# A change to a kernel

A Trainium2 kernel in Tile for eight cores. Each change is traced through the code before it is run; then its result is given, and at the end why.

## The inputs

From the reference program:

~~~python
D_MODEL = 1024
BATCH = 1
SEQ = 512
DEPTH = 1
MIX_WIDTH = 512
RG_BLOCKS = 8
RG_BLOCK = MIX_WIDTH // RG_BLOCKS
RG_C = 8.0
CONV_WIDTH = 4
SB_HEADS = 8
SB_HEAD_DIM = MIX_WIDTH // SB_HEADS
Q_BLOCK = 128
HG_HEADS = 4
HG_KEY_DIM = MIX_WIDTH // HG_HEADS
HG_VAL_DIM = MIX_WIDTH // HG_HEADS
HG_CHUNK = 64
D_FF = 4 * D_MODEL
N_BRANCH = 3
N_NORMS = 4
EPS = 1e-6
LB_FLOOR = 1e-30
IN_WIDTHS = (MIX_WIDTH,) * 8 + (D_MODEL,) * 3
D_IN = 8 * MIX_WIDTH + 3 * D_MODEL
kernel_name = "hybrid_rglru_stickbreak_hgrn2_trunk"
_drawn_inputs = setup_float32
def setup_float32(seed: int = 0) -> dict:
    key = jax.random.key(0)
    ks = jax.random.split(key, 20)
    f32 = jnp.float32
    nrm = lambda k, s: jax.random.normal(k, s, f32)
    x = nrm(ks[0], (BATCH, SEQ, D_MODEL))
    ln_gains = 1.0 + 0.02 * nrm(ks[1], (DEPTH, N_NORMS, D_MODEL))
    w_in = nrm(ks[2], (DEPTH, D_MODEL, D_IN)) * D_MODEL ** -0.5
    conv_w = nrm(ks[3], (DEPTH, CONV_WIDTH, MIX_WIDTH)) * CONV_WIDTH ** -0.5
    conv_b = 0.01 * nrm(ks[4], (DEPTH, MIX_WIDTH))
    rg_w_a = nrm(ks[5], (DEPTH, RG_BLOCKS, RG_BLOCK, RG_BLOCK)) * RG_BLOCK ** -0.5
    rg_b_a = 0.01 * nrm(ks[6], (DEPTH, MIX_WIDTH))
    rg_w_x = nrm(ks[7], (DEPTH, RG_BLOCKS, RG_BLOCK, RG_BLOCK)) * RG_BLOCK ** -0.5
    rg_b_x = 0.01 * nrm(ks[8], (DEPTH, MIX_WIDTH))
    u = jax.random.uniform(ks[9], (DEPTH, MIX_WIDTH), f32, minval=0.9, maxval=0.999)
    p = u ** (1.0 / RG_C)
    rg_lambda = jnp.log(p) - jnp.log1p(-p)
    lb_logits = 0.1 * nrm(ks[10], (DEPTH, MIX_WIDTH))
    hgrn_norm = 1.0 + 0.02 * nrm(ks[11], (DEPTH, HG_VAL_DIM))
    w_branch = nrm(ks[12], (DEPTH, N_BRANCH, MIX_WIDTH, D_MODEL)) * MIX_WIDTH ** -0.5
    w_out = nrm(ks[13], (DEPTH, D_MODEL, D_MODEL)) * D_MODEL ** -0.5
    w_up = nrm(ks[14], (DEPTH, D_MODEL, D_FF)) * D_MODEL ** -0.5
    w_down = nrm(ks[15], (DEPTH, D_FF, D_MODEL)) * D_FF ** -0.5
    return {"x": x, "ln_gains": ln_gains, "w_in": w_in, "conv_w": conv_w, "conv_b": conv_b,
            "rg_w_a": rg_w_a, "rg_b_a": rg_b_a, "rg_w_x": rg_w_x, "rg_b_x": rg_b_x,
            "rg_lambda": rg_lambda, "lb_logits": lb_logits, "hgrn_norm": hgrn_norm,
            "w_branch": w_branch, "w_out": w_out, "w_up": w_up, "w_down": w_down}
def setup_float32(seed=0):
    import zlib
    import numpy as np
    out = dict(_drawn_inputs(seed))
    spreads = {}
    factors = {}
    for name, (base, spread) in spreads.items():
        noise = np.random.default_rng([zlib.crc32(name.encode()), seed]).standard_normal(out[name].shape)
        drawn = base * np.exp(spread * noise) if base else spread * noise
        out[name] = __import__('jax').numpy.asarray(drawn.astype(out[name].dtype))
    for name, factor in factors.items():
        out[name] = (out[name] * factor).astype(out[name].dtype)
    return out
def setup_inputs():
    return {k: jnp.asarray(v).astype(jnp.bfloat16) for k, v in setup_float32(0).items()}
~~~

## The kernel

This version passes the check below.

~~~python
import math
from concourse import mybir
import concourse.bass as bass
from concourse.masks import make_identity
bf = mybir.dt.bfloat16
f32 = mybir.dt.float32
AF = mybir.ActivationFunctionType
ALU = mybir.AluOpType
G8 = [list(range(8))]
ALLC = ("core_a", "core_b", "hbm")
def input_shard_spec():
    return {
        "w_up": (None, None, ALLC),
        "w_down": (None, ALLC, None),
        "conv_w": (None, None, ALLC),
        "conv_b": (None, ALLC),
        "rg_w_a": (None, ALLC, None, None),
        "rg_w_x": (None, ALLC, None, None),
        "rg_b_a": (None, ALLC),
        "rg_b_x": (None, ALLC),
        "rg_lambda": (None, ALLC),
        "hgrn_norm": (None, "hbm"),
    }
def kernel(tc, ins, outs):
    nc = tc.nc
    out = outs[0]
    ds = bass.ds
    V, S, P, T = nc.vector, nc.scalar, nc.gpsimd, nc.tensor
    x = ins["x"][0]
    w_in = ins["w_in"][0]
    with tc.sbuf_pool(name="sb", bufs=1) as sb, tc.psum_pool(name="ps", bufs=7) as pp, \
            tc.psum_pool(name="acc", bufs=1) as pa, \
            tc.manual_schedule(engines={mybir.EngineType.PE, mybir.EngineType.Activation, mybir.EngineType.Pool, mybir.EngineType.DVE}):
        def ps(shape, dt=f32):
            return pp.tile(shape, dt, name="bank")
        xb = [sb.tile([128, 1024], bf, name=f"xin{b}") for b in range(4)]
        lam = sb.tile([128, 1], bf, name="lam")
        g0r = sb.tile([8, 128], bf, name="g0r")
        with nc.allow_non_contiguous_dma(reason="small per-channel vectors"):
            for h in range(2):
                nc.gpsimd.dma_start(out=lam[h * 64:(h + 1) * 64, :],
                                    in_=ins["rg_lambda"][0].rearrange("(p o) -> p o", o=1))
        nc.gpsimd.dma_start(out=g0r[:], in_=ins["ln_gains"][0, 0].rearrange("(k p) -> k p", p=128))
        for b in range(4):
            nc.sync.dma_start(out=xb[b][:], in_=x[b * 128:(b + 1) * 128, :])
        pid = nc.partition_id()
        win = sb.tile([128, 8, 1024], bf, name="win", tag="big16")
        head = pid // 2
        def wload(eng, c0, n, off):
            eng.dma_start(out=win[:, :, c0:c0 + n],
                          in_=w_in[:, ds(off, n)].rearrange("(k p) n -> p k n", p=128))
        cw = sb.tile([64, 4], bf, name="cw")
        cb = sb.tile([128, 1], bf, name="cb")
        bax = sb.tile([128, 2], bf, name="bax")
        hgn = sb.tile([128, 1], bf, name="hgn")
        wax = sb.tile([128, 128], bf, name="wax")
        wload(nc.sync, 0, 128, head * 128 + 2560)
        wload(nc.sync, 128, 128, head * 128 + 2048)
        cols = [(256, 1536), (320, 3072), (384, 512), (448, 1024), (512, 0), (576, 3584)]
        cols += [(640 + hc * 192 + c * 64, 4096 + c * 1024 + hc * 512) for hc in range(2) for c in range(3)]
        def col(src):
            return src.rearrange("(p o) -> p o", o=1)
        lo, hi = slice(0, 64), slice(64, 128)
        small_loads = [(cw[:], ins["conv_w"][0].rearrange("k p -> p k")), (cb[lo, :], col(ins["conv_b"][0])),
                       (cb[hi, :], col(ins["conv_b"][0]))]
        for h in (lo, hi):
            small_loads += [(wax[h, 0:64], ins["rg_w_a"][0, 0]), (wax[h, 64:128], ins["rg_w_x"][0, 0])]
        small_loads.append((hgn[hi, :], col(ins["hgrn_norm"][0])))
        for h in (lo, hi):
            small_loads += [(bax[h, 0:1], col(ins["rg_b_a"][0])), (bax[h, 1:2], col(ins["rg_b_x"][0]))]
        with nc.allow_non_contiguous_dma(reason="small per-channel vectors"):
            for (c0, off), (dst, src) in zip(cols, small_loads):
                wload(nc.sync, c0, 64, pid * 64 + off)
                nc.sync.dma_start(out=dst, in_=src)
        wb = sb.tile([128, 3, 4, 1024], bf, name="wb", tag="big24")
        wo = sb.tile([128, 8, 1024], bf, name="wo")
        xo = sb.tile([128, 512], bf, name="xo")
        gb = sb.tile([128, 2, 512], bf, name="gb")
        g3 = sb.tile([128, 256], bf, name="g3")
        def wbload(br):
            nc.sync.dma_start(out=wb[:, br], in_=ins["w_branch"][0, br].rearrange("(j p) n -> p j n", p=128))
        wbload(0)
        wbload(1)
        wbload(2)
        for h in range(2):
            nc.sync.dma_start(out=xo[h * 64:(h + 1) * 64, :], in_=x[ds(pid * 64, 64), h * 512:(h + 1) * 512])
            nc.sync.dma_start(out=gb[h * 64:(h + 1) * 64],
                              in_=ins["ln_gains"][0, 1:3, h * 512:(h + 1) * 512][None].to_broadcast([64, 2, 512]))
        for q in range(4):
            nc.sync.dma_start(out=g3[q * 32:(q + 1) * 32],
                              in_=ins["ln_gains"][0, 3:4, q * 256:(q + 1) * 256].to_broadcast([32, 256]))
        def woload(h):
            nc.sync.dma_start(out=wo[:, :, h * 512:(h + 1) * 512],
                              in_=ins["w_out"][0].rearrange("(k p) n -> p k n", p=128)[:, :, h * 512:(h + 1) * 512])
        woload(0)
        zerom = sb.tile([128, 512], bf, name="zerom")
        V.memset(zerom[:], 0.0)
        nhalf = sb.tile([128, 1], f32, name="nhalf")
        V.memset(nhalf[:], -0.5)
        euler = sb.tile([128, 1], f32, name="euler")
        V.memset(euler[:], math.exp(-1.0))
        ident = sb.tile([128, 128], bf, name="ident")
        make_identity(nc, ident[:])
        negm = sb.tile([128, 128], bf, name="negm")
        P.affine_select(out=negm[:], in_=zerom[:, 0:128], pattern=[[-1, 128]], compare_op=ALU.is_gt, fill=-1e30,
                        base=0, channel_multiplier=1)
        onesm = sb.tile([128, 128], bf, name="onesm")
        V.memset(onesm[:], 1.0)
        masks = sb.tile([128, 6, 32], bf, name="masks")
        V.memset(masks[0:32, 1:6, :], 0.0)
        A3 = sb.tile([128, 4, 128], bf, name="A3")
        V.memset(A3[:], 0.0)
        epst = sb.tile([128, 1], f32, name="epst")
        V.memset(epst[:], 1e-6)
        warm = ps([128, 512])
        for _ in range(10):
            T.matmul(warm[:], zerom[:, 0:128], zerom[:], start=True, stop=True)
        dsg = sb.tile([128, 1], f32, name="dsg")
        S.activation(out=dsg[:], in_=onesm[:, 0:1], func=AF.Ln)
        hT = sb.tile([128, 8, 512], bf, name="hT", tag="big8")
        fps = ps([128, 512])
        qps = ps([128, 512])
        vi = sb.tile([128, 4, 128], bf, name="vi")
        invs, tps = {}, {}
        g0f = sb.tile([128, 8], f32, name="g0f")
        g0p = ps([128, 8], bf)
        T.transpose(g0p[:], g0r[:], ident[0:8, 0:8])
        lamf = sb.tile([128, 1], f32, name="lamf")
        la = sb.tile([128, 1], f32, name="la")
        NA = 2
        def square(b):
            junk = sb.tile([128, 1024], bf, name="junk", bufs=2)
            ssq = sb.tile([128, 1], f32, name=f"ssq{b}")
            if b == 1:
                V.scalar_tensor_tensor(out=junk[:], in0=xb[b][:], scalar=1.0, in1=xb[b][:], op0=ALU.mult,
                                       op1=ALU.mult, accum_out=ssq[:])
            else:
                S.activation(out=junk[:], in_=xb[b][:], func=AF.Square, accum_out=ssq[:])
            inv = sb.tile([128, 1], f32, name=f"inv{b}")
            P.tensor_scalar(out=inv[:], in0=ssq[:], scalar1=1.0 / 1024, scalar2=1e-6, op0=ALU.mult, op1=ALU.add)
            P.tensor_tensor(out=inv[:], in0=inv[:], in1=nhalf[:], op=ALU.pow)
            invs[b] = inv
        def xscale(b):
            xs = sb.tile([128, 1024], bf, name="xs", bufs=2)
            V.tensor_scalar(out=xs[:], in0=xb[b][:], scalar1=invs[b][:], scalar2=None, op0=ALU.mult)
            tp = [ps([128, NA, 128], bf), ps([128, 8 - NA, 128], bf)]
            for k in range(8):
                T.transpose(tp[0][:, k, :] if k < NA else tp[1][:, k - NA, :], xs[:, k * 128:(k + 1) * 128], ident[:])
            tps[b] = tp
        def evac(b):
            t = slice(b * 128, (b + 1) * 128)
            for k in range(NA):
                S.activation(out=hT[:, k, t], in_=tps[b][0][:, k, :], func=AF.Copy, scale=g0f[:, k:k + 1])
            V.tensor_tensor(out=hT[:, NA:8, t], in0=tps[b][1][:],
                            in1=g0f[:, NA:8, None].to_broadcast([128, 8 - NA, 128]), op=ALU.mult)
        def fq(b, pst, c0):
            t = slice(b * 128, (b + 1) * 128)
            for k in range(8):
                T.matmul(pst[:, t], win[:, k, c0:c0 + 128], hT[:, k, t], start=(k == 0), stop=(k == 7))
        def vv(b):
            t = slice(b * 128, (b + 1) * 128)
            for k in range(8):
                T.matmul(vps[:, b, :], hT[:, k, t], win[:, k, 256:384], start=(k == 0), stop=(k == 7))
        def proj(c0):
            p_ = ps([128, 512])
            for k in range(8):
                T.matmul(p_[:], win[:, k, c0:c0 + 128], hT[:, k, :], start=(k == 0), stop=(k == 7))
            return p_
        square(0)
        square(1)
        square(2)
        xscale(0)
        V.tensor_copy(out=g0f[:], in_=g0p[:])
        xscale(1)
        evac(0)
        S.activation(out=la[:], in_=lam[:], func=AF.Abs)
        P.tensor_tensor(out=la[:], in0=euler[:], in1=la[:], op=ALU.pow)
        square(3)
        fq(0, fps, 0)
        xscale(2)
        evac(1)
        S.activation(out=la[:], in_=la[:], func=AF.Ln, bias=1.0)
        S.activation(out=dsg[:], in_=zerom[:, 0:1], func=AF.Sigmoid)
        fq(1, fps, 0)
        fq(0, qps, 128)
        xscale(3)
        evac(2)
        evac(3)
        V.tensor_copy(out=lamf[:], in_=lam[:])
        fq(1, qps, 128)
        fq(2, fps, 0)
        fq(2, qps, 128)
        fq(3, fps, 0)
        fq(3, qps, 128)
        P.tensor_copy(out=masks[0:32, 0, :], in_=ident[0:32, 0:32])
        for i in range(5):
            m = 1 << i
            v = masks[0:32, 1 + i, :].rearrange("p (n two m) -> p n two m", two=2, m=m)[:, :, 1, :]
            o = onesm[0:32, 0:32].rearrange("p (n two m) -> p n two m", two=2, m=m)[:, :, 1, :]
            n = 32 // (2 * m)
            P.affine_select(out=v, in_=o, pattern=[[-2 * m, n], [0, m]], compare_op=ALU.is_ge, fill=0.0,
                            base=0, channel_multiplier=1)
            P.affine_select(out=v, in_=v, pattern=[[2 * m, n], [0, m]], compare_op=ALU.is_gt, fill=0.0,
                            base=m, channel_multiplier=-1)
        for q in range(1, 4):
            P.tensor_copy(out=masks[q * 32:(q + 1) * 32], in_=masks[0:32])
        sf = sb.tile([128, 512], f32, name="sf")
        S.activation(out=sf[:], in_=fps[:], func=AF.Sigmoid)
        kk = sb.tile([128, 512], bf, name="kk")
        S.activation(out=kk[:], in_=fps[:], func=AF.Sigmoid, scale=-1.0)
        sq = sb.tile([128, 512], bf, name="sq")
        S.activation(out=sq[:], in_=qps[:], func=AF.Sigmoid)
        Es = {1: sb.tile([128, 512], f32, name="E1")}
        V.tensor_scalar(out=Es[1][:], in0=sf[:], scalar1=1e-30, scalar2=None, op0=ALU.add)
        for m in (1, 2, 4, 8, 16, 32, 64):
            Es[2 * m] = sb.tile([128, 256 // m], f32, name=f"E{2 * m}")
            Ev = Es[m][:].rearrange("p (n two) -> p n two", two=2)
            V.tensor_tensor(out=Es[2 * m][:], in0=Ev[:, :, 0], in1=Ev[:, :, 1], op=ALU.mult)
        qq = sb.tile([128, 512], bf, name="qq")
        V.tensor_tensor(out=qq[:], in0=qps[:], in1=sq[:], op=ALU.mult)
        Qr = sb.tile([128, 512], f32, name="Qr")
        V.tensor_tensor(out=Qr[:], in0=qq[:], in1=Es[1][:], op=ALU.mult)
        Kr = sb.tile([128, 512], f32, name="Kr")
        P.tensor_copy(out=Kr[:], in_=kk[:])
        qkps = proj(384)
        rgps = proj(512)
        Lt = {}
        def level(m):
            L = sb.tile([128, 512], bf, name=f"L{m}")
            Lt[m] = L
            Lv = L[:].rearrange("p (n two m) -> p n two m", two=2, m=m)
            Qv = Qr[:].rearrange("p (n two m) -> p n two m", two=2, m=m)
            Kv = Kr[:].rearrange("p (n two m) -> p n two m", two=2, m=m)
            P.tensor_copy(out=Lv[:, :, 0, :], in_=Kv[:, :, 0, :])
            V.tensor_copy(out=Lv[:, :, 1, :], in_=Qv[:, :, 1, :])
            if m < 256:
                n = 512 // (2 * m)
                Ev = Es[m][:].rearrange("p (n two) -> p n two", two=2)
                V.tensor_tensor(out=Qv[:, :, 1, :], in0=Qv[:, :, 1, :],
                                in1=Ev[:, :, 0:1].to_broadcast([128, n, m]), op=ALU.mult)
                P.tensor_tensor(out=Kv[:, :, 0, :], in0=Kv[:, :, 0, :],
                                                    in1=Ev[:, :, 1:2].to_broadcast([128, n, m]), op=ALU.mult)
        ya = sb.tile([64, 1, 512], bf, name="ya")
        ybo = sb.tile([64, 3, 512], bf, name="ybo")
        gt = sb.tile([128, 8, 192], bf, name="gt")
        gr = sb.tile([128, 8, 192], bf, name="gr")
        yar = sb.tile([64, 8, 1, 64], bf, name="yar")
        ybor = sb.tile([64, 8, 3, 64], bf, name="ybor")
        coll = tc.collective(replica_groups=G8, shared_outs=[gr[:], yar[:], ybor[:]], sems=3, stream="a")
        cc = coll.__enter__()
        def a2a(i, dst, src, pat="R p c S f -> S p R c f"):
            inc = cc.remote_dma_broadcast_einops(dst[:], src, remote_sem=cc.sems[i], rearrange=pat)
            cc.wait_inc(cc.sems[i], inc, acquire=[dst[:]])
        gps = {}
        def gate(i):
            gp = ps([128, 2, 192])
            for si in range(2):
                t0 = (2 * i + si) * 64
                for k in range(8):
                    for hc in range(2):
                        T.matmul(gp[hc * 64:(hc + 1) * 64, si, :], hT[:, k, t0:t0 + 64],
                                 win[:, k, 640 + hc * 192:832 + hc * 192], start=(k == 0), stop=(k == 7))
            gps[i] = gp
        def gate_out(i, eng=P):
            tg = sb.tile([128, 2, 192], f32, name="tg", bufs=2)
            S.activation(out=tg[:], in_=gps[i][:], func=AF.Tanh, scale=0.5)
            eng.tensor_scalar(out=gt[:, 2 * i:2 * i + 2, :], in0=tg[:], scalar1=0.5, scalar2=0.5, op0=ALU.mult,
                              op1=ALU.add)
        qT = sb.tile([64, 512], bf, name="qT")
        kT = sb.tile([64, 512], bf, name="kT")
        S.activation(out=qT[:], in_=qkps[0:64, :], func=AF.Copy, scale=0.125)
        S.copy(out=kT[:], in_=qkps[64:128, :])
        chunks = [(512, [(3, 0)]), (512, [(2, 0), (0, 384)]), (256, [(1, 0)])]
        wts = {}
        prs = {tb: sb.tile([128, 128 * (tb + 1) + 1], bf, name=f"pr{tb}") for tb in range(4)}
        for tb in range(4):
            V.memset(prs[tb][:, 128 * (tb + 1):], 1.0)
        def attn_z(ci):
            w, parts = chunks[ci]
            zp = ps([128, w])
            for tb, off in parts:
                n = 128 * (tb + 1)
                T.matmul(zp[:, off:off + n], qT[:, tb * 128:(tb + 1) * 128], kT[:, 0:n], start=True, stop=True,
                         skip_group_check=True)
                T.matmul(zp[:, off + n - 128:off + n], ident[:], negm[:], start=False, stop=True,
                         skip_group_check=True)
            return zp
        def attn_sig(ci, zp):
            w, parts = chunks[ci]
            keep = sb.tile([128, w], f32, name=f"keep{ci}", tag=f"keep{ci}")
            S.activation(out=keep[:], in_=zp[:], func=AF.Sigmoid, scale=-1.0)
            sz = sb.tile([128, w], bf, name=f"sz{ci}")
            S.activation(out=sz[:], in_=zp[:], func=AF.Sigmoid)
            return keep, sz
        def attn_w(ci, keep, sz):
            for tb, off in chunks[ci][1]:
                n = 128 * (tb + 1)
                kv = keep[:, off:off + n][:, ::-1]
                V.tensor_tensor_scan(out=prs[tb][:, 0:n][:, ::-1], data0=kv, data1=kv, initial=1.0,
                                     op0=ALU.mult, op1=ALU.min)
                wt = sb.tile([128, n], bf, name=f"wt{tb}")
                V.tensor_tensor(out=wt[:], in0=sz[:, off:off + n], in1=prs[tb][:, 1:n + 1], op=ALU.mult)
                wts[tb] = wt
        z0 = attn_z(0)
        z1 = attn_z(1)
        z2 = attn_z(2)
        level(1)
        gsc = sb.tile([128, 1], f32, name="gsc")
        V.memset(gsc[0:64, :], 1.0)
        V.tensor_copy(out=gsc[64:128, :], in_=hgn[64:128, :])
        xr = sb.tile([128, 515], bf, name="xr")
        V.memset(xr[:, 0:3], 0.0)
        cwf = sb.tile([64, 4], f32, name="cwf")
        V.tensor_copy(out=cwf[:], in_=cw[:])
        dg = sb.tile([64, 4, 64], bf, name="dg")
        for k in range(4):
            V.tensor_scalar(out=dg[:, k, :], in0=ident[0:64, 0:64], scalar1=cwf[:, k:k + 1], scalar2=None,
                            op0=ALU.mult)
        cbf = sb.tile([128, 1], f32, name="cbf")
        V.tensor_copy(out=cbf[:], in_=cb[:])
        lm = sb.tile([128, 1], f32, name="lm")
        V.tensor_scalar(out=lm[:], in0=lamf[:], scalar1=-1.0, scalar2=0.0, op0=ALU.mult, op1=ALU.max)
        cneg = sb.tile([128, 1], f32, name="cneg")
        V.tensor_scalar(out=cneg[:], in0=lm[:], scalar1=la[:], scalar2=-8.0, op0=ALU.add, op1=ALU.mult)
        S.activation(out=xr[:, 3:515], in_=rgps[:], func=AF.Copy, scale=gsc[:])
        sg = sb.tile([128, 512], bf, name="sg")
        S.activation(out=sg[64:128, :], in_=rgps[64:128, :], func=AF.Sigmoid)
        level(2)
        sz0 = attn_sig(0, z0)
        cps = ps([128, 256])
        for k in range(4):
            for h in range(2):
                T.matmul(cps[h * 64:(h + 1) * 64, :], dg[:, k, :], xr[0:64, h * 256 + k:h * 256 + k + 256],
                         start=(k == 0), stop=(k == 3))
        xc = sb.tile([128, 256], bf, name="xc")
        S.activation(out=xc[:], in_=cps[:], func=AF.Identity, bias=cbf[:])
        level(4)
        baxf = sb.tile([128, 2], f32, name="baxf")
        V.tensor_copy(out=baxf[:], in_=bax[:])
        level(8)
        vps = ps([128, 4, 128])
        vv(0)
        vv(1)
        rps = ps([128, 2, 256])
        for h in range(2):
            hs = slice(h * 64, (h + 1) * 64)
            for i in range(2):
                T.matmul(rps[hs, i, :], wax[hs, i * 64:(i + 1) * 64], xc[hs, :], start=True, stop=True)
        vv(2)
        vv(3)
        sz1 = attn_sig(1, z1)
        def small(sc, i, lt, rt):
            for tb in range(4):
                for q in range(4):
                    t = slice(tb * 128 + q * 32, tb * 128 + q * 32 + 32)
                    T.matmul(sc[q * 32:(q + 1) * 32, i, tb, :], lt[:, t], rt[:, t], start=True, stop=True,
                             tile_position=(0, q * 32), skip_group_check=True)
        Am = sb.tile([128, 6, 4, 32], bf, name="Am")
        def masked(sc, i0, n):
            V.tensor_tensor(out=Am[:, i0:i0 + n], in0=sc[:],
                            in1=masks[:, i0:i0 + n, None, :].to_broadcast([128, n, 4, 32]), op=ALU.mult)
        sca = ps([128, 4, 4, 32])
        small(sca, 0, kk, qq)
        for i in range(3):
            small(sca, 1 + i, Lt[1 << i], Lt[1 << i])
        level(16)
        attn_w(0, *sz0)
        level(32)
        masked(sca, 0, 4)
        ri = sb.tile([128, 2, 256], f32, name="ri", tag="sf")
        for i in range(2):
            S.activation(out=ri[:, i, :], in_=rps[:, i, :], func=AF.Sigmoid, bias=baxf[:, i:i + 1])
        sz2 = attn_sig(2, z2)
        level(64)
        level(128)
        level(256)
        gate(0)
        scb = ps([128, 2, 4, 32])
        small(scb, 0, Lt[8], Lt[8])
        small(scb, 1, Lt[16], Lt[16])
        th = sb.tile([128, 256], f32, name="th")
        S.activation(out=th[:], in_=ri[:, 0, :], func=AF.Tanh, scale=cneg[:])
        a = sb.tile([128, 256], f32, name="a")
        S.activation(out=a[:], in_=ri[:, 0, :], func=AF.Exp, scale=cneg[:])
        ix = sb.tile([128, 256], f32, name="ix")
        a2 = sb.tile([128, 256], f32, name="a2")
        S.activation(out=a2[:], in_=a[:], func=AF.Square)
        P.tensor_tensor(out=ix[:], in0=ri[:, 1, :], in1=xc[:], op=ALU.mult)
        gate_out(0)
        S.copy(out=vi[:], in_=vps[:])
        gate(1)
        V.scalar_tensor_tensor(out=a2[:], in0=a2[:], scalar=1.0, in1=th[:], op0=ALU.add, op1=ALU.mult)
        V.tensor_scalar(out=a2[:], in0=a2[:], scalar1=-1.0, scalar2=0.0, op0=ALU.mult, op1=ALU.max)
        masked(scb, 4, 2)
        A2 = sb.tile([128, 2, 4, 32], bf, name="A2")
        P.tensor_tensor(out=A2[:], in0=Am[:, 0:2], in1=Am[:, 2:4], op=ALU.add)
        P.tensor_tensor(out=A2[:], in0=A2[:], in1=Am[:, 4:6], op=ALU.add)
        for q in range(4):
            qs = slice(q * 32, q * 32 + 32)
            P.tensor_tensor(out=A3[qs, :, qs], in0=A2[qs, 0], in1=A2[qs, 1], op=ALU.add)
        attn_w(1, *sz1)
        attn_w(2, *sz2)
        sc67 = ps([128, 4, 96])
        for tb in range(4):
            t0 = tb * 128
            T.matmul(sc67[0:64, tb, 32:96], Lt[64][:, t0:t0 + 64], Lt[64][:, t0 + 64:t0 + 128], start=True, stop=True,
                     skip_group_check=True)
            for j in range(2):
                T.matmul(sc67[j * 64:j * 64 + 32, tb, 0:32], Lt[32][:, t0 + j * 64:t0 + j * 64 + 32],
                         Lt[32][:, t0 + j * 64 + 32:t0 + j * 64 + 64], start=True, stop=True,
                         tile_position=(0, j * 64), skip_group_check=True)
        sc8 = ps([128, 2, 128])
        for j in range(2):
            T.matmul(sc8[:, j, :], Lt[128][:, 2 * j * 128:(2 * j + 1) * 128],
                     Lt[128][:, (2 * j + 1) * 128:(2 * j + 2) * 128], start=True, stop=True)
        sc9 = ps([128, 2, 256])
        for j in range(2):
            T.matmul(sc9[:, j, :], Lt[256][:, j * 128:(j + 1) * 128], Lt[256][:, 256:512], start=True, stop=True)
        gate_out(1)
        mu = sb.tile([128, 256], f32, name="mu")
        sqn = sb.tile([128, 256], f32, name="sqn")
        S.activation(out=sqn[:], in_=a2[:], func=AF.Sqrt)
        S.activation(out=dsg[:], in_=zerom[:, 0:1], func=AF.Tanh)
        S.copy(out=A3[0:64, :, 64:128], in_=sc67[0:64, :, 32:96])
        for j in range(2):
            S.copy(out=A3[j * 64:j * 64 + 32, :, j * 64 + 32:j * 64 + 64], in_=sc67[j * 64:j * 64 + 32, :, 0:32])
        A6 = sb.tile([128, 256], bf, name="A6")
        S.copy(out=A6[:], in_=sc8[:].rearrange("p b t -> p (b t)"))
        A7 = sb.tile([128, 512], bf, name="A7")
        S.copy(out=A7[:], in_=sc9[:].rearrange("p b t -> p (b t)"))
        P.tensor_tensor(out=mu[:], in0=sqn[:], in1=ix[:], op=ALU.mult)
        P.tensor_tensor(out=ybo[:, 2, :], in0=xr[64:128, 3:515], in1=sg[64:128, :], op=ALU.mult)
        gate(2)
        gate_out(2)
        wT = sb.tile([128, 10, 128], bf, name="wT")
        order = [(3, s) for s in range(4)] + [(2, s) for s in range(3)] + [(0, 0)] + [(1, s) for s in range(2)]
        where = {p: i for i, p in enumerate(order)}
        def attn_t(lo, hi, eng):
            wtp = ps([128, hi - lo, 128], bf)
            for i in range(lo, hi):
                tb, s_ = order[i]
                T.transpose(wtp[:, i - lo, :], wts[tb][:, s_ * 128:(s_ + 1) * 128], ident[:])
            eng(out=wT[:, lo:hi, :], in_=wtp[:])
        attn_t(0, 4, S.copy)
        attn_t(4, 10, V.tensor_copy)
        gate(3)
        gate_out(3)
        ops = pa.tile([64, 512], f32, name="ops")
        T.matmul(ops[:], zerom[:, 0:64], zerom[:], start=True, stop=True, skip_group_check=True)
        def av(A, col, sblk, tblk):
            T.matmul(ops[:, tblk * 128:(tblk + 1) * 128], vi[:, sblk, 64:128], A[:, col:col + 128],
                     start=False, stop=True, skip_group_check=True)
        for b in range(4):
            av(A3[:, b, :], 0, b, b)
        av(A6, 0, 0, 1)
        av(A6, 128, 2, 3)
        for j in range(2):
            for tb in range(2):
                av(A7, j * 256 + tb * 128, j, 2 + tb)
        V.tensor_copy(out=mu[0:64, 0:1], in_=ix[0:64, 0:1])
        hs0 = sb.tile([128, 256], f32, name="hs0")
        V.tensor_tensor_scan(out=hs0[0:64, :], data0=a[0:64, :], data1=mu[0:64, :], initial=0.0, op0=ALU.mult,
                             op1=ALU.add)
        S.copy(out=ya[:, 0, 0:256], in_=hs0[0:64, :])
        car = sb.tile([128, 1], f32, name="car")
        V.tensor_copy(out=car[64:128, :], in_=hs0[0:64, 255:256])
        V.tensor_tensor_scan(out=ya[:, 0, 256:512], data0=a[64:128, :], data1=mu[64:128, :], initial=car[64:128, :],
                             op0=ALU.mult, op1=ALU.add)
        S.copy(out=ybo[:, 1, :], in_=ops[:])
        ybp = ps([64, 512])
        for tb in range(4):
            for s_ in range(tb + 1):
                T.matmul(ybp[:, tb * 128:(tb + 1) * 128], vi[:, s_, 0:64], wT[:, where[(tb, s_)], :],
                         start=(s_ == 0), stop=(s_ == tb))
        S.copy(out=ybo[:, 0, :], in_=ybp[:])
        a2a(1, ybor, ybo[:].rearrange("p c (s f) -> p c s f", s=8))
        a2a(2, yar, ya[:].rearrange("p c (s f) -> p c s f", s=8))
        a2a(0, gr, gt[:], "R p S f -> S p R f")
        coll.__exit__(None, None, None)
        wu = sb.tile([128, 8, 512], bf, name="wu")
        wd = sb.tile([128, 4, 1024], bf, name="wd")
        S.copy(out=wo[0:64, 0, 512:513], in_=ya[:, 0, 511:512])
        S.copy(out=wu[0:64, 0, 0:1], in_=ya[:, 0, 511:512])
        S.copy(out=wd[0:64, 0, 0:1], in_=ya[:, 0, 511:512])
        woload(1)
        nc.sync.dma_start(out=wu[:], in_=ins["w_up"][0].rearrange("(k p) n -> p k n", p=128))
        nc.sync.dma_start(out=wd[:], in_=ins["w_down"][0].rearrange("(k p) n -> p k n", p=128))
        warm = ps([128, 512])
        for _ in range(9):
            T.matmul(warm[:], zerom[:, 0:128], zerom[:], start=True, stop=True)
        pair = sb.tile([128, 128], f32, name="pair")
        quad = sb.tile([128, 128], f32, name="quad")
        for t_, w in ((pair, 64), (quad, 32)):
            for o in range(0, 128, w):
                V.tensor_copy(out=t_[o:o + w].rearrange("p (a b) -> p a b", b=w),
                              in_=ident[o:o + w, None, o:o + w].to_broadcast([w, 128 // w, w]))
        st = sb.tile([128, 3, 4], f32, name="st")
        V.memset(st[:, 1:3, 3:4], 0.0)
        def jk(w=512):
            t_ = sb.tile([128, 512], bf, name="jk", tag="junk", bufs=2)
            return t_[:, 0:w]
        yKb = sb.tile([128, 3, 4, 64], bf, name="yKb")
        yKa = sb.tile([128, 1, 4, 64], bf, name="yKa")
        def regroup(k_, r_, eng=V.tensor_copy):
            rv = r_.rearrange("p (j two) c f -> p two c j f", two=2)
            eng(out=k_[0:64], in_=rv[:, 0])
            eng(out=k_[64:128], in_=rv[:, 1])
        osq = sb.tile([128, 4, 64], bf, name="osq")
        orv = ybor[:, :, 1, :].rearrange("p (j two) f -> p two j f", two=2)
        for i in range(2):
            V.tensor_tensor(out=osq[i * 64:(i + 1) * 64], in0=orv[:, i], in1=orv[:, i], op=ALU.mult)
        regroup(yKb[:, 1:3], ybor[:, :, 1:3, :])
        nps = ps([128, 2])
        for j in range(2):
            T.matmul(nps[:, j:j + 1], osq[:, 2 * j:2 * j + 2, :].rearrange("p a f -> p (a f)"), onesm[:, 0:1],
                     start=True, stop=True)
        rin = sb.tile([128, 2], f32, name="rin")
        V.tensor_scalar(out=rin[:], in0=nps[:], scalar1=1.0 / 128, scalar2=1e-6, op0=ALU.mult, op1=ALU.add)
        P.tensor_tensor(out=rin[:], in0=rin[:], in1=nhalf[:].to_broadcast([128, 2]), op=ALU.pow)
        regroup(yKb[:, 0:1], ybor[:, :, 0:1, :], S.copy)
        og = sb.tile([128, 4, 64], f32, name="og")
        V.tensor_tensor(out=og[:], in0=yKb[:, 1], in1=yKb[:, 2], op=ALU.mult)
        regroup(yKa[:], yar[:], S.copy)
        rhi = sb.tile([128, 2], bf, name="rhi")
        rlo = sb.tile([128, 2], bf, name="rlo")
        V.tensor_copy(out=rhi[:], in_=rin[:])
        V.tensor_tensor(out=rlo[:], in0=rin[:], in1=rhi[:], op=ALU.subtract)
        def prod(tag, a_, b_):
            t_ = sb.tile([128, 512], f32, name=f"pr_{tag}", tag=tag)
            P.tensor_tensor(out=t_[:], in0=a_, in1=b_, op=ALU.mult)
            return t_
        xg1 = prod("keep0", xo[:], gb[:, 0])
        g1sq = prod("keep1", gb[:, 0], gb[:, 0])
        g12 = prod("Qr", gb[:, 0], gb[:, 1])
        xg2 = prod("Kr", xo[:], gb[:, 1])
        def gview(c):
            return gr[:, :, c * 64:(c + 1) * 64]
        def branch(br, src):
            bp = ps([128, 8, 64])
            for j in range(4):
                for h in range(2):
                    T.matmul(bp[h * 64:(h + 1) * 64].rearrange("p r f -> p (r f)"), src[:, j, :],
                             wb[:, br, j, h * 512:(h + 1) * 512], start=(j == 0), stop=(j == 3))
            return bp
        bpb = branch(1, yKb[:, 0])
        rbp = ps([128, 4, 64])
        for j in range(2):
            for n, r_ in enumerate((rhi, rlo)):
                T.matmul(rbp[:, 2 * j:2 * j + 2, :].rearrange("p a f -> p (a f)"),
                         r_[:, j:j + 1].to_broadcast([128, 128]), ident[:], start=(n == 0), stop=(n == 1))
        bpa = branch(0, yKa[:, 0])
        yc = sb.tile([128, 4, 64], bf, name="yc")
        V.tensor_tensor(out=yc[:], in0=og[:], in1=rbp[:], op=ALU.mult)
        bpc = branch(2, yc)
        S.activation(out=jk(), in_=xo[:], func=AF.Square, accum_out=st[:, 0, 3:4])
        S.activation(out=dsg[:], in_=epst[:], func=AF.Sqrt)
        mT = sb.tile([128, 4, 128], bf, name="mT")
        mtps = [ps([128, 2, 128]) for _ in range(2)]
        gb_ = [sb.tile([128, 8, 64], bf, name=f"gbr{c}", tag=f"L{1 << c}") for c in range(3)]
        for n, (c, bp) in enumerate(((1, bpb), (0, bpa), (2, bpc))):
            for i in range(2):
                rs = slice(i * 4, i * 4 + 4)
                V.tensor_tensor(out=gb_[c][:, rs], in0=bp[:, rs], in1=gview(c)[:, rs], op=ALU.mult)
                for k in range(2):
                    T.matmul(mtps[i][:, k, :], gb_[c][:, i * 4 + 2 * k:i * 4 + 2 * k + 2, :].rearrange("p r f -> p (r f)"),
                             ident[:], start=(n == 0 and k == 0), stop=True, skip_group_check=True)
        S.copy(out=mT[:, 0:2, :], in_=mtps[0][:])
        V.tensor_copy(out=mT[:, 2:4, :], in_=mtps[1][:])
        sqo = sb.tile([128, 512], f32, name="sqo", tag="sf")
        splits = [slice(0, 192), slice(192, 384), slice(384, 512)]
        o_ps = []
        for cs in splits:
            op_ = ps([128, cs.stop - cs.start])
            o_ps.append(op_)
            for cc_ in range(4):
                for hc in range(2):
                    for h in range(2):
                        T.matmul(op_[h * 64:(h + 1) * 64, :], mT[:, cc_, hc * 64:(hc + 1) * 64],
                                 wo[:, hc * 4 + cc_, h * 512 + cs.start:h * 512 + cs.stop],
                                 start=(cc_ == 0 and hc == 0), stop=(cc_ == 3 and hc == 1))
        def sum_c(i):
            cs = splits[i]
            V.scalar_tensor_tensor(out=jk(cs.stop - cs.start), in0=o_ps[i][:], scalar=2.0, in1=xg1[:, cs],
                                   op0=ALU.mult, op1=ALU.mult, accum_out=st[:, i, 2:3])
            S.activation(out=sqo[:, cs], in_=o_ps[i][:], func=AF.Square, accum_out=st[:, i, 0:1])
        def sum_b(i):
            cs = splits[i]
            V.scalar_tensor_tensor(out=jk(cs.stop - cs.start), in0=sqo[:, cs], scalar=1.0, in1=g1sq[:, cs],
                                   op0=ALU.mult, op1=ALU.mult, accum_out=st[:, i, 1:2])
        sum_c(0)
        sum_c(1)
        sum_b(0)
        sum_c(2)
        sum_b(1)
        sum_b(2)
        def keep_warm(n, b_=None):
            for _ in range(n):
                T.matmul((b_ or warm)[:], zerom[:, 0:128], zerom[:], start=True, stop=True)
        stp = ps([128, 4])
        for i in range(3):
            T.matmul(stp[:], pair[:], st[:, i, :], start=(i == 0), stop=(i == 2))
        warm = ps([128, 512])
        keep_warm(11)
        stc = sb.tile([128, 4], f32, name="stc")
        o12 = sb.tile([128, 512], f32, name="o12", tag="E1")
        V.tensor_tensor(out=o12[:, splits[0]], in0=o_ps[0][:], in1=g12[:, splits[0]], op=ALU.mult)
        V.tensor_tensor(out=o12[:, splits[2]], in0=o_ps[2][:], in1=g12[:, splits[2]], op=ALU.mult)
        V.tensor_copy(out=stc[:], in_=stp[:])
        V.tensor_tensor(out=o12[:, splits[1]], in0=o_ps[1][:], in1=g12[:, splits[1]], op=ALU.mult)
        r1 = sb.tile([128, 1], f32, name="r1")
        S.activation(out=r1[:], in_=stc[:, 0:1], func=AF.Sqrt, scale=1.0 / 1024, bias=epst[:])
        rq = sb.tile([128, 1], f32, name="rq")
        V.tensor_scalar(out=rq[:], in0=stc[:, 0:1], scalar1=1.0 / 1024, scalar2=1e-6, op0=ALU.mult, op1=ALU.add)
        V.reciprocal(out=rq[:], in_=rq[:])
        V.reciprocal(out=r1[:], in_=r1[:])
        V.scalar_tensor_tensor(out=rq[:], in0=stc[:, 1:2], scalar=rq[:], in1=stc[:, 3:4], op0=ALU.mult, op1=ALU.add)
        n2 = sb.tile([128, 1], f32, name="n2")
        V.scalar_tensor_tensor(out=n2[:], in0=stc[:, 2:3], scalar=r1[:], in1=rq[:], op0=ALU.mult, op1=ALU.add)
        V.tensor_scalar(out=n2[:], in0=n2[:], scalar1=0.0, scalar2=None, op0=ALU.max)
        r2 = sb.tile([128, 1], f32, name="r2")
        S.activation(out=r2[:], in_=n2[:], func=AF.Sqrt, scale=1.0 / 1024, bias=epst[:])
        xh = sb.tile([128, 512], f32, name="xh", tag="E2x")
        def xh_part(a_, b_):
            V.scalar_tensor_tensor(out=xh[:, a_:b_], in0=o12[:, a_:b_], scalar=r1[:], in1=xg2[:, a_:b_], op0=ALU.mult,
                                   op1=ALU.add)
        xh_part(0, 192)
        V.reciprocal(out=r2[:], in_=r2[:])
        h2 = sb.tile([128, 512], bf, name="h2")
        h2T = [sb.tile([128, 2, 2, 64], bf, name=f"h2T{i}") for i in range(2)]
        ha = [sb.tile([128, 8, 4, 64], bf, name=f"ha{i}") for i in range(2)]
        with tc.collective(replica_groups=G8, shared_outs=[t_[:] for t_ in ha], sems=2, stream="b") as cc:
            for i in range(2):
                cs = slice(i * 256, (i + 1) * 256)
                if i == 0:
                    xh_part(192, 256)
                    S.activation(out=h2[:, cs], in_=xh[:, cs], func=AF.Copy, scale=r2[:])
                else:
                    xh_part(256, 512)
                    V.tensor_scalar(out=h2[:, cs], in0=xh[:, cs], scalar1=r2[:], scalar2=None, op0=ALU.mult)
                tp = ps([128, 2, 2, 64], bf)
                for c in range(2):
                    T.transpose(tp[:, c].rearrange("p h f -> p (h f)"),
                                h2[:, (2 * i + c) * 128:(2 * i + c + 1) * 128], ident[:])
                (V.tensor_copy if i else S.copy)(out=h2T[i][:].rearrange("p h c f -> p c h f"), in_=tp[:])
                keep_warm(1 if i == 0 else 6)
                inc = cc.remote_dma_broadcast_einops(ha[i][:], h2T[i][:].rearrange("p h c f -> p (h c) f"),
                                                     remote_sem=cc.sems[i], repeat="R p k f -> S p R k f")
                cc.wait_inc(cc.sems[i], inc, acquire=[ha[i][:]])
        og1 = sb.tile([128, 512], f32, name="og1", tag="keep0")
        x1 = sb.tile([128, 512], f32, name="x1", tag="keep1")
        for i, cs in enumerate(splits):
            V.tensor_tensor(out=og1[:, cs], in0=o_ps[i][:], in1=gb[:, 0, cs], op=ALU.mult)
        V.scalar_tensor_tensor(out=x1[:], in0=og1[:], scalar=r1[:], in1=xo[:], op0=ALU.mult, op1=ALU.add)
        u = sb.tile([128, 4, 512], bf, name="u")
        ups = [ps([128, 512]) for _ in range(4)]
        for i in range(2):
            for c in range(4):
                for j in range(4):
                    k = (j // 2) * 4 + 2 * i + j % 2
                    T.matmul(ups[c][:].rearrange("p (r f) -> p r f", r=8), wu[:, k, c * 128:(c + 1) * 128],
                             ha[i][:, :, j, :], start=(i == 0 and j == 0), stop=(i == 1 and j == 3))
        for c in range(4):
            rl = sb.tile([128, 512], bf, name="rl", bufs=2)
            S.activation(out=rl[:], in_=ups[c][:], func=AF.Relu)
            V.tensor_tensor(out=u[:, c, :], in0=rl[:], in1=rl[:], op=ALU.mult)
        x1q = [sb.tile([128, 256], f32, name=f"x1q{i}") for i in range(2)]
        for hf in range(2):
            for q in range(4):
                P.tensor_copy(out=x1q[hf][q * 32:(q + 1) * 32, :],
                              in_=x1[(q // 2) * 64 + hf * 32:(q // 2) * 64 + hf * 32 + 32,
                                     (q % 2) * 256:(q % 2) * 256 + 256])
        dd_ = sb.tile([128, 2, 8, 256], bf, name="dd", tag="big8")
        dd = [dd_[:, i] for i in range(2)]
        dr_ = sb.tile([128, 2, 8, 256], bf, name="dr", tag="big16")
        dr = [dr_[:, i] for i in range(2)]
        yo = [sb.tile([128, 256], bf, name=f"yo{i}") for i in range(2)]
        yall_ = sb.tile([128, 2, 8, 256], bf, name="yall", tag="big24")
        yall = [yall_[:, i] for i in range(2)]
        with tc.collective(replica_groups=G8, shared_outs=[dr_[:], yall_[:]], sems=4, stream="c") as cc:
            for hf in range(2):
                for grp in (((0, 1), (2,), (3,)) if hf == 0 else ((0,), (1,), (2,), (3,))):
                    dps = {s2: ps([128, 2, 256]) for s2 in grp}
                    for c in range(4):
                        for s2 in grp:
                            for si in range(2):
                                t0 = (s2 * 2 + si) * 64 + hf * 32
                                for q in range(4):
                                    T.matmul(dps[s2][q * 32:(q + 1) * 32, si, :], u[:, c, t0:t0 + 32],
                                             wd[:, c, q * 256:(q + 1) * 256], start=(c == 0 and si == 0),
                                             stop=(c == 3), tile_position=(0, q * 32), skip_group_check=True)
                    for s2 in grp:
                        (V.tensor_copy if s2 % 2 else S.copy)(out=dd[hf][:, 2 * s2:2 * s2 + 2, :], in_=dps[s2][:])
                inc = cc.remote_dma_broadcast_einops(dr[hf], dd[hf], remote_sem=cc.sems[hf],
                                                     rearrange="R p S f -> S p R f")
                cc.wait_inc(cc.sems[hf], inc, acquire=[dr[hf]])
            for hf in range(2):
                mp = ps([128, 256])
                for r in range(8):
                    T.matmul(mp[:], ident[:], dr[hf][:, r, :], start=(r == 0), stop=(r == 7))
                s3 = sb.tile([128, 1], f32, name=f"s3{hf}")
                S.activation(out=jk(256), in_=mp[:], func=AF.Square, accum_out=s3[:])
                yt = sb.tile([128, 256], f32, name=f"yt{hf}")
                V.tensor_tensor(out=yt[:], in0=mp[:], in1=g3[:], op=ALU.mult)
                p3 = ps([128, 1])
                if hf == 0:
                    wm = ps([128, 512])
                    keep_warm(2, wm)
                T.matmul(p3[:], quad[:], s3[:], start=True, stop=True)
                if hf == 0:
                    keep_warm(3, wm)
                r3 = sb.tile([128, 1], f32, name=f"r3{hf}")
                S.activation(out=r3[:], in_=p3[:], func=AF.Sqrt, scale=1.0 / 1024, bias=epst[:])
                V.reciprocal(out=r3[:], in_=r3[:])
                V.scalar_tensor_tensor(out=yo[hf][:], in0=yt[:], scalar=r3[:], in1=x1q[hf][:], op0=ALU.mult,
                                       op1=ALU.add)
                inc = cc.remote_dma_broadcast_einops(yall[hf], yo[hf][:], remote_sem=cc.sems[2 + hf],
                                                     repeat="R p f -> S p R f")
                cc.wait_inc(cc.sems[2 + hf], inc, acquire=[yall[hf]])
        for hf in range(2):
            for q in range(4):
                (nc.sync if q % 2 else nc.scalar).dma_start(
                    out=out[0].rearrange("(r h f) (q c) -> h q f r c", r=8, h=2, q=4)[hf, q],
                    in_=yall[hf][q * 32:(q + 1) * 32])
~~~

## The check

Each version is built for the chip and then run in the instruction-level simulator with its race detector on. The run must end, and the outputs must be finite and agree with the reference within bounds. A version can fail by a data race, a semaphore race, a deadlock, NaN or inf, wrong values, a read of memory that it has not written, or a refusal by the build. The simulator fills memory that was never written with NaN and refuses most reads of bytes that still belong to an earlier tile. Tile gives a tile its slot at its first write; tiles of one tag take their slots in the order in which the code first writes them, while other ready work may be reordered; a deadlock over slots is found when the kernel is built. The race detector takes semaphore waits and drains, with what follows from them, as order. Queue order serves between TensorE's matmuls and transposes, except in the row-tile case below; on another engine it does not order a compute instruction's write after an earlier compute instruction's read, whatever the distance. It also counts as data races, when nothing orders them, two engines on one PSUM bank and 32-partition quadrant, reads included; two matmuls from different row tiles of one tiling mode into one bank and quadrant; and two Pool instructions in which different Q7 cores both read or both write the same 16 partitions, the cores being counted from each operand's start partition. A wait on an engine's compute instruction covers its earlier compute instructions. Most reads of SBUF or PSUM bytes last written under another tensor's name are refused, padding included.

## Change 1, to the kernel above

~~~diff
--- before.py
+++ after.py
@@ -2,6 +2,8 @@
 from concourse import mybir
 import concourse.bass as bass
 from concourse.masks import make_identity
+from concourse.libnrt import PhysicalAddress, logical_to_physical_core_id
+from concourse.kernels.custom_comms.operand import get_peer_info
 bf = mybir.dt.bfloat16
 f32 = mybir.dt.float32
 AF = mybir.ActivationFunctionType
@@ -677,6 +679,21 @@
         yall_ = sb.tile([128, 2, 8, 256], bf, name="yall", tag="big24")
         yall = [yall_[:, i] for i in range(2)]
         with tc.collective(replica_groups=G8, shared_outs=[dr_[:], yall_[:]], sems=4, stream="c") as cc:
+            def gather(hf):
+                for arm in tc.SwitchCoreId([mybir.EngineType.Pool], n=256):
+                    rank = arm.logical % 8
+                    node = arm.node_id_4
+                    root = PhysicalAddress.from_phys(logical_to_physical_core_id(arm.logical - rank, node), node_id=node)
+                    peer = get_peer_info(arm.pa, root)
+                    cc.remote_dma(yall[hf][:, rank, :], yo[hf][:], remote_sem=cc.sems[2 + hf], pid=root.pnc,
+                                  routing_id=root.rid, dma_engine_mask=peer.peer_dma_mask)
+                    if rank == 0:
+                        inc = 0
+                        for r in range(8):
+                            src = PhysicalAddress.from_phys(logical_to_physical_core_id(arm.logical + r, node),
+                                                            node_id=node)
+                            inc += get_peer_info(src, root).peer_dma_mask.bit_count()
+                        cc.wait_inc(cc.sems[2 + hf], inc, acquire=[yall[hf]])
             for hf in range(2):
                 for grp in (((0, 1), (2,), (3,)) if hf == 0 else ((0,), (1,), (2,), (3,))):
                     dps = {s2: ps([128, 2, 256]) for s2 in grp}
@@ -713,9 +730,7 @@
                 V.reciprocal(out=r3[:], in_=r3[:])
                 V.scalar_tensor_tensor(out=yo[hf][:], in0=yt[:], scalar=r3[:], in1=x1q[hf][:], op0=ALU.mult,
                                        op1=ALU.add)
-                inc = cc.remote_dma_broadcast_einops(yall[hf], yo[hf][:], remote_sem=cc.sems[2 + hf],
-                                                     repeat="R p f -> S p R f")
-                cc.wait_inc(cc.sems[2 + hf], inc, acquire=[yall[hf]])
+                gather(hf)
         for hf in range(2):
             for q in range(4):
                 (nc.sync if q % 2 else nc.scalar).dma_start(
~~~

### Trace

1. Hunks in order.
 - Imports: `PhysicalAddress`, `logical_to_physical_core_id`, `get_peer_info`. No memory is touched.
 - New `gather(hf)` inside collective "c": a Pool switch over core ids. Each arm sends `yo[hf]` to `yall[hf][:, rank, :]` on `root` using `cc.sems[2 + hf]`. A `cc.wait_inc` appears only under `if rank == 0`.
 - In the second `hf` loop, the broadcast into `yall[hf]` and its `wait_inc` are removed and `gather(hf)` replaces them. The output loop at the end is not altered.

2. Shapes of the new send. `yall_` is `[128, 2, 8, 256]` bf16, `yall[hf]` is `[128, 8, 256]`, so `yall[hf][:, rank, :]` is `[128, 256]`. The source `yo[hf][:]` is `[128, 256]` bf16. For rank 0, 3 and 7 the byte offsets within a half are 0, 1536 and 3584, each 512 bytes long; rank 7 ends at 4096, exactly the half. The old pattern `"R p f -> S p R f"` put sender R in the same slice, so on the receiving core the layout is unchanged. No index leaves the tile.

3. Destination of the send. `rank = arm.logical % 8`, and root's logical id is `arm.logical - rank`. Arm 0 gives root 0, arm 3 gives 3 - 3 = 0, arm 7 gives 0; for a later group, arm 13 has rank 5 and root 8. So all eight members of a group target one core. The old call had an S axis over all receivers: every core received eight slices. The new one makes one core receive eight slices and seven cores receive none.

4. Does the wait on root count what arrives? For rank 0 the code runs r = 0..7, takes `get_peer_info(src, root).peer_dma_mask.bit_count()` for each and sums it. Each sender uses `dma_engine_mask=peer.peer_dma_mask` from `get_peer_info(arm.pa, root)`, the same function on the same pair. If each sending engine posts one increment, the sum matches; the increment rule of `remote_dma` is not printed. The wait needs all of `inc`, which agrees with the Trainium skill's DMA page: a partial count does not show which bytes have landed. The two halves use separate semaphores, 2 and 3, both within `sems=4`, and 0 and 1 remain with `dr`. No mix-up of counts shows here.

5. Could the arrival on root run over live bytes of `wb`? `yall` has `tag="big24"`, shared with `wb`, `[128, 3, 4, 1024]` bf16 = 24576 bytes per partition, with `bufs=1`. `yall` needs 2 * 8 * 256 * 2 = 8192. The last reads of `wb` are the three `branch` calls, which precede collective "b" and all of "c". `yall_[:]` remains in `shared_outs` of collective "c", as it was when seven other cores wrote it remotely. A sender reaches `gather(0)` only after its `dr[0]` is complete: `mp` reads all eight r slices of `dr`, so every core has sent its `dd[0]`, which follows from `u`, from `ha`, and so from work after its own branches. The data chain therefore places root's `wb` reads before any arrival.

6. Is `yo[hf]` ready when Pool sends it? Its writer is `V.scalar_tensor_tensor(out=yo[hf][:], ...)`, just ahead of `gather(hf)` in the code, and it is a named operand of the send, so Tile generates the wait. There is one `yo` tile per half, so the second half does not overwrite the first in flight.

7. What went with the removed block? On every core the old code had two things: eight slices arriving in `yall[hf]`, and a wait of the full `inc` with `acquire=[yall[hf]]`. Now an arm with rank 1..7 contains only the send. No `wait_inc` stands in such an arm, and by step 3 nothing arrives in its local `yall`. Its own send names `yall[hf][:, rank, :]` as an address, but `pid=root.pnc` and `routing_id=root.rid` place the bytes on root.

8. Who reads `yall` afterwards? The unaltered last loop: for hf in 0, 1 and q in 0..3, `dma_start(out=..., in_=yall[hf][q * 32:(q + 1) * 32])`. It is outside any rank test, so all eight cores run all eight DMAs. First trip, hf = 0, q = 0, on `nc.scalar`: partitions 0..31, all eight r slices, 4096 bytes per partition. A middle trip, hf = 0, q = 3, on `nc.sync`: partitions 96..127, same bytes. Last, hf = 1, q = 3: partitions 96..127, bytes 4096..8191.

9. On rank 3, who wrote those bytes last? Candidates in the text are `yall[hf]` as destination in `gather`, which goes to rank 0, and the earlier holder of the slot. No memset or copy touches `yall`. The `big24` slot was last filled by `wbload(0)`, `wbload(1)` and `wbload(2)` under the name `wb`. Bytes 0..8191 of each partition are `wb[:, 0]`, the branch 0 weights. The output DMA thus reads, under the name `yall`, bytes last written under `wb`. That is a read the check refuses. It is not NaN: the weights are finite bf16 values.

10. Does any line spare the non-root cores? The `if rank == 0` guards only the wait. The output loop has no `If` on `pid`, and `acquire=[yall[hf]]` in the rank 0 arm moves no data to another core. If the read were let through, cores 1..7 would store branch weights as their output, a wrong-value result; the refusal of the read comes before that. Whether output of cores other than 0 is compared is not printed, but the refusal does not depend on the comparison.

11. Remaining places. Cores 1..7 have no wait on semaphores 2 and 3, so no hang comes from missing increments there; root's senders do not depend on root's wait, so there is no cycle. How collective "c" leaves with the wait inside one arm is not printed. PSUM use is untouched, and `SwitchCoreId` on Pool handles addresses only, with `yo` and `yall` both in SBUF.

12. Weighing. Root appears sound by steps 2 to 6. On seven cores the final DMA has no writer of `yall`, on every schedule, and meets bytes of `wb`. The forecast is a refused read of another tile's data at the first output DMA on a non-root core; wrong values would be the next candidate, and a pass would need the check to ignore those cores' reads.

Verdict before the run: it reads memory that it has not written, or goes out of bounds (chance of passing: 14 in 100).

### Result

The version read memory that it had not written, or went out of bounds.

~~~text
concourse.bass_interp.WorkerFailure: Worker process crashed during simulation: 2 (exit code 1), 3 (exit code 1), 4 (exit code 1), 5 (exit code 1), 6 (exit code 1), 7 (exit code 1), 8 (exit code 1)
Worker 2 raised RuntimeError: Attempt to read data for sbuf tensor yall_1281 (id: 181) accessed memory that's potentially conflicting with
- wb_157 (line 77, id: 18)
(The other workers' errors are in this exception's `raised`, and on stderr.)
~~~

## Trying a fix

Steps 3, 8 and 9 found this: workers 2 to 8 are ranks 1 to 7, whose output DMA reads `yall_1281` where only `wb_157` was written. A repair can deliver the gathered halves to them; root can forward each half after its wait, keeping the gather and every core's output.

~~~diff
--- before.py
+++ after.py
@@ -695,4 +695,13 @@
                             inc += get_peer_info(src, root).peer_dma_mask.bit_count()
                         cc.wait_inc(cc.sems[2 + hf], inc, acquire=[yall[hf]])
+                        for r in range(1, 8):
+                            dst = PhysicalAddress.from_phys(logical_to_physical_core_id(arm.logical + r, node),
+                                                            node_id=node)
+                            cc.remote_dma(yall[hf], yall[hf], remote_sem=cc.sems[2 + hf], pid=dst.pnc,
+                                          routing_id=dst.rid,
+                                          dma_engine_mask=get_peer_info(root, dst).peer_dma_mask)
+                    else:
+                        inc = get_peer_info(root, arm.pa).peer_dma_mask.bit_count()
+                        cc.wait_inc(cc.sems[2 + hf], inc, acquire=[yall[hf]])
             for hf in range(2):
                 for grp in (((0, 1), (2,), (3,)) if hf == 0 else ((0,), (1,), (2,), (3,))):
~~~

Root's sends read `yall[hf]`, so they wait for its eight slices; ranks 1 to 7 then receive the whole half, and their output DMAs wait for root's count. No core's first send of a half depends on root's forward of that half, so no cycle appears. The risks are one name as both source and destination of a send, seven sends in one arm only, and a count that assumes one increment per mask bit. These weigh less than leaving seven outputs unwritten. Chance of passing: 66 in 100.

The patched version passed the check.

The run confirms that forwarding from root gives the seven cores a writer of `yall[hf]`; it was simulated, not on a chip. The patch cures the fault. It gives up delivery to one core alone, and root's seven sends per half wait for all eight slices. The message names `wb_157` for "Worker 2" alone, so the pair on the other six is inferred. "leaving seven outputs unwritten" is inexact: the output loop has no rank test, and those cores would have stored weights.

## Why change 1 failed

The deciding rule is the check's own: most reads of bytes last written under another tensor's name are refused, this output DMA's among them. Before the change, the broadcast pushed eight slices to every core and so wrote all of `yall[hf]` there before the output loop. A wait does not replace that writer: a `wait_inc` in one arm only declares a count, and the join pads the other arms up to it, which moves no data.

On a chip the code would store weights as those seven outputs. Whether anything uses them is not printed, so the harm is open; not run.

The trace in hindsight. Step 9 decided it, on steps 3 and 8, which hold.

Step 11 is false in "Cores 1..7 have no wait on semaphores 2 and 3": the join pads their count to root's, so the output DMAs after it do wait, and in the failing version the padding alone satisfied them.

Step 10 left open whether the other cores' outputs are compared. The patched version fills them with the gathered result, so its pass does not settle that. Step 4 left the increment rule of `remote_dma` open; the patched version's sums over mask bits passed for root's eight senders and for the single forward to each other core. The failing version was built and reached its output DMAs, so collective "c" can be left with the wait inside one arm, which step 11 left open.

To carry over. When an all-to-all push becomes a gather to one core, list every core that still reads the receive buffer and find who writes it there under that name, especially in a reused tag slot. A wait padded at the join is no writer.
